# A change to a kernel

A Trainium2 kernel in Tile. Each change is traced through the code before it is run; then its result is given, and at the end why.

## The inputs

From the reference program:

~~~python
D_MODEL = 1024
BATCH = 1
SEQ = 1024
DEPTH = 2
CHUNK = 64
N_MIXERS = 2
N_S5_LAYERS = (DEPTH + 1) // 2
N_SGU_LAYERS = DEPTH // 2
BRANCH = D_MODEL
S5_GROUP = 16
S5_GROUPS = BRANCH // S5_GROUP
S5_STATE = 64
SGU_BLOCK = 128
SGU_HEADS = 8
SGU_HEAD_DIM = BRANCH // SGU_HEADS
RMS_EPS = 1e-6
LN_EPS = 1e-5
DT_MIN = 1e-3
DT_MAX = 1e-1
RE_CLIP = -1e-4
kernel_name = "hybrid_s5_gmlp_streaming_trunk"
_first_inputs = setup_inputs
_narrow_inputs = setup_inputs
~~~

## The kernel

This version passes the check below. Parts that the changes do not touch are left out, as marked.

~~~python
import math
from contextlib import ExitStack
import numpy as np
import concourse.bass as bass
import concourse.tile as tile
from concourse import mybir
from concourse.masks import make_identity
from concourse._compat import with_exitstack
F32 = mybir.dt.float32
F32R = mybir.dt.float32r
I32 = mybir.dt.int32
AF = mybir.ActivationFunctionType
ALU = mybir.AluOpType
PSUM = bass.MemoryType.PSUM
DRAM = bass.MemoryType.DRAM
P = 128
D = 1024
KT = D // P
G = 64
HG = 16
NS = 64
L = 8
NC = D // L
NH = NC - 1 + HG
HALF = 512
MAGIC = 12582912.0
START = 4
RATE = (25, 20)
LAG = {"tab": -1, "gen": 0, "pe": 1, "cs": 1, "in": 3, "state": 5, "toep": 6, "out": 8, "toep2": 2, "out2": 0}
DIRECT = 7
EARLY = 3
EC = 2
MMB = 4
PREP = 0
MINB = {"wn": 2, "b0": 2, "wt": 2, "cs": 2, "us": 2, "hh": 2}
RMS_EPS = 1e-6
LN_EPS = 1e-5
RE_CLIP = -1e-4
def split_const(value, bits, parts):
    out = []
    rest = value
    for _ in range(parts - 1):
        e = math.floor(math.log2(abs(rest)))
        q = 2.0 ** (e - bits + 1)
        c = math.floor(rest / q) * q
        out.append(c)
        rest -= c
    out.append(float(np.float32(rest)))
    return out
@with_exitstack
def trunk(ctx, tc, x, norm_g, final_g, s5_w_in, A_re, A_im, log_dt, B_re, B_im, C_re, C_im,
          s5_D, w_glu, b_glu, s5_w_out, sgu_w_in, ln_g, ln_b, w_s, b_s, sgu_w_out, out):
    nc = tc.nc
    V, S, GP, T, Q = nc.vector, nc.scalar, nc.gpsimd, nc.tensor, nc.sync
    x2 = x[0]
    o2 = out[0]
    const = ctx.enter_context(tc.tile_pool(name="const", bufs=1))
    wsp = ctx.enter_context(tc.tile_pool(name="ws", bufs=2))
    stp = ctx.enter_context(tc.tile_pool(name="st", bufs=2))
    smp = ctx.enter_context(tc.tile_pool(name="small", bufs=2))
    psp = ctx.enter_context(tc.tile_pool(name="ps", bufs=1, space=PSUM))
    drp = ctx.enter_context(tc.tile_pool(name="dr", bufs=1, space=DRAM))
    ident = const.tile([P, P], F32, name="ident")
    make_identity(nc, ident)
    def mmps():
        return psp.tile([P, HALF], F32, name="mm", tag="mm", bufs=MMB)
    aux_n = [0]
    def auxps():
        aux_n[0] += 1
        return psp.tile([P, HALF], F32, name="aux", tag="aux", bufs=8 - MMB)
    rawp = []
    raw_n = [0]
    def raw_tile(shape):
        raw_n[0] += 1
        return rawp[raw_n[0] % len(rawp)].tile(shape, F32, name="raw", tag="raw")
    def mm3(ps, a, b, first, last):
        (ah, al), (bh, bl) = a, b
        T.matmul(ps, lhsT=ah, rhs=bh, start=first, stop=False)
        T.matmul(ps, lhsT=ah, rhs=bl, start=False, stop=False)
        T.matmul(ps, lhsT=al, rhs=bh, start=False, stop=last)
    def sub_hi(eng, lo, src, hi):
        eng.tensor_tensor(lo, src, hi.bitcast(F32), ALU.subtract)
    def rsqrt(v, w=1):
        y, t, q = (smp.tile([P, w], F32, name=f"rs_{c}{w}") for c in "ytq")
        def square_by_v():
            if w == 1:
                V.scalar_tensor_tensor(t, y, y[:, 0:1], v, ALU.mult, ALU.mult)
            else:
                V.tensor_tensor(t, y, y, ALU.mult)
                V.tensor_tensor(t, t, v, ALU.mult)
        V.tensor_scalar(y.bitcast(I32), v.bitcast(I32), -0.5, 1597463007.0, ALU.mult, ALU.add)
        square_by_v()
        V.scalar_tensor_tensor(y, t, -3.0, y, ALU.add, ALU.mult)
        square_by_v()
        V.tensor_scalar(q, t, -0.01171875, 0.15625, ALU.mult, ALU.add)
        V.tensor_tensor(q, q, t, ALU.mult)
        V.scalar_tensor_tensor(y, q, -0.9375, y, ALU.add, ALU.mult)
        return y
    def load_w(src, col0, lo_eng=None, raw=None):
        if raw is None:
            raw = raw_tile([P, KT, P])
        Q.dma_start(raw, src[:, col0:col0 + P].rearrange("(k p) c -> p k c", p=P))
        hi = wsp.tile([P, KT, P], F32R, name="w_hi", tag="hi")
        lo = wsp.tile([P, KT, P], F32R, name="w_lo", tag="lo")
        S.activation(hi, raw, AF.Copy)
        sub_hi(lo_eng or V, lo, raw, hi)
        return hi, lo
    def project(ps, w, a, half):
        hi, lo = w
        mh, ml = a
        cs = slice(half * HALF, (half + 1) * HALF)
        for k in range(KT):
            mm3(ps, (hi[:, k], lo[:, k]), (mh(k)[:, cs], ml(k)[:, cs]), k == 0, k == KT - 1)
    def load_panel(src, col0, hi, lo, c0, lo_eng=None):
        for kc in range(KT // 2):
            raw = raw_tile([P, 2, HALF])
            Q.dma_start(raw, src[2 * kc * P:2 * (kc + 1) * P, col0:col0 + HALF].rearrange("(k p) c -> p k c", p=P))
            for i in range(2):
                h = hi(2 * kc + i)[:, c0:c0 + HALF]
                S.activation(h, raw[:, i], AF.Copy)
                sub_hi(lo_eng or V, lo(2 * kc + i)[:, c0:c0 + HALF], raw[:, i], h)
    def apply_panel(ps, a, n, hi, lo, c0):
        ahi, alo = a
        ns = slice(n * P, (n + 1) * P)
        for k in range(KT):
            mm3(ps, (ahi(k, ns), alo(k, ns)), (hi(k)[:, c0:c0 + HALF], lo(k)[:, c0:c0 + HALF]), k == 0, k == KT - 1)
    def cmul(eng, orr, oi, ar, ai, br, bi, t):
        eng.tensor_tensor(orr, ar, br, ALU.mult)
        eng.tensor_tensor(t, ai, bi, ALU.mult)
        eng.tensor_tensor(orr, orr, t, ALU.subtract)
        eng.tensor_tensor(oi, ar, bi, ALU.mult)
        eng.tensor_tensor(t, ai, br, ALU.mult)
        eng.tensor_tensor(oi, oi, t, ALU.add)
    A = ctx.enter_context(tc.tile_pool(name="A", bufs=1))
    ahi = A.tile([P, KT, D], F32R, name="ahi")
    alo = A.tile([P, KT, D], F32R, name="alo")
    def a_hi(k):
        return ahi[:, k]
    def a_lo(k):
        return alo[:, k]
    a_ops = (a_hi, a_lo)
    g0 = const.tile([P, KT], F32, name="g0")
    bglu = const.tile([P, KT], F32, name="bglu")
    rawp.append(ctx.enter_context(tc.tile_pool(name="raw1", bufs=1, side="right")))
    held_cm = tc.tile_pool(name="held", bufs=1)
    held = held_cm.__enter__()
    per_cm = tc.tile_pool(name="per", bufs=1, side="right")
    per = per_cm.__enter__()
    tmp_cm = tc.tile_pool(name="ptmp", bufs=1, side="right")
    ptmp = tmp_cm.__enter__()
    xp_cm = tc.tile_pool(name="xp", bufs=1, side="right")
    xp = xp_cm.__enter__()
    xh = [xp.tile([P, 4, D], F32, name=f"xh{h}") for h in range(2)]
    dr = [xp.tile([P, 4, P], F32, name=f"dr{h}") for h in range(2)]
    def load_x(half, b0, b1, c0, c1):
        Q.dma_start(xh[half][:, b0:b1, c0:c1],
                    x2[half * HALF + b0 * P:half * HALF + b1 * P, c0:c1].rearrange("(b p) c -> p b c", p=P))
    def x_norm(half):
        junk = xp.tile([P, D], F32, name="junk")
        ss, v = xp.tile([P, 4], F32, name=f"ss{half}"), xp.tile([P, 4], F32, name=f"v{half}")
        for b in range(4):
            S.activation(junk, xh[half][:, b], AF.Square, accum_out=ss[:, b:b + 1])
        V.tensor_scalar(v, ss, 1.0 / D, RMS_EPS, ALU.mult, ALU.add)
        r = rsqrt(v, 4)
        for b in range(4):
            V.tensor_scalar(dr[half][:, b], ident, r[:, b:b + 1], None, ALU.mult)
    def x_tiles(half, ks):
        for k in ks:
            ps = mmps() if half == 0 and 4 <= k < 7 else auxps()
            for b in range(4):
                T.matmul(ps[:, b * P:(b + 1) * P], lhsT=xh[half][:, b, k * P:(k + 1) * P], rhs=dr[half][:, b],
                         start=True, stop=True)
            hv = ahi[:, k, half * HALF:(half + 1) * HALF]
            S.activation(hv, ps, AF.Copy, scale=g0[:, k:k + 1])
            V.scalar_tensor_tensor(alo[:, k, half * HALF:(half + 1) * HALF], ps, g0[:, k:k + 1], hv.bitcast(F32),
                                   ALU.mult, ALU.subtract)
    n_tmp = [0]
    def tmp(shape=(P, G), dt=F32):
        n_tmp[0] += 1
        return ptmp.tile(list(shape), dt, name=f"t{n_tmp[0]}")
    anat = tmp((G, 4, NS))
    ldt = tmp()
    bn = tmp((P, G, HG))
    bs = tmp((P, G, HG))
    cnat = xp.tile([P, KT, 3, NS], F32, name="cnat")
    dskip = held.tile([P, KT], F32, name="dskip")
    kpad = [held.tile([P, (2 * L - 1) * HG], F32, name=f"kpad{i}") for i in range(2)]
    eyej = held.tile([P, HG], F32, name="eyej")
    def load_params():
        for r in range(2):
            Q.dma_start(anat[:, r], A_re[0])
            Q.dma_start(anat[:, 2 + r], A_im[0])
        Q.dma_start(ldt, log_dt[0].partition_broadcast(P))
        Q.dma_start(bn[0:NS], B_re[0].rearrange("g p h -> p g h"))
        Q.dma_start(bn[NS:P], B_im[0].rearrange("g p h -> p g h"))
        for i, src in enumerate((C_re, C_im, C_re)):
            Q.dma_start(cnat[:, :, i], src[0].rearrange("g h p -> (g h) p").rearrange("(t r) p -> r t p", r=P))
        Q.dma_start(bs[0:NS], bn[NS:P])
        Q.dma_start(bs[NS:P], bn[0:NS])
        Q.dma_start(dskip, s5_D[0].rearrange("(b p) -> p b", p=P))
    ar, ai = tmp(), tmp()
    def a_params():
        ps = auxps()
        T.transpose(ps[:, 0:G], anat[:, 0:2].rearrange("p a b -> p (a b)"), ident[0:G, 0:G])
        T.transpose(ps[:, G:2 * G], anat[:, 2:4].rearrange("p a b -> p (a b)"), ident[0:G, 0:G])
        V.tensor_scalar(ar, ps[:, 0:G], RE_CLIP, None, ALU.min)
        V.tensor_copy(ai, ps[:, G:2 * G])
    def s5_params():
        ts, stt, tt = V.tensor_scalar, V.scalar_tensor_tensor, V.tensor_tensor
# ... lines 210 to 249 left out
        ea = held.tile([P, 2, G], F32, name="ea")
# ... lines 251 to 254 left out
        tv = th[:, 0:G].rearrange("p (b u g) -> p b u g", u=2, g=4)
# ... lines 256 to 260 left out
        n, nh, nl, r = tmp(sh2), tmp(sh2), tmp(sh2), tmp(sh2)
# ... lines 262 to 301 left out
        eb = per.tile([P, 2, 32, 17], F32, name="eb")
        ea16 = per.tile([P, 2, 32, 8], F32, name="ea16")
        te = xp.tile([P, 32, 8], F32, name="te")
        for e, size, lo in ((eb, 17, G), (ea16, 8, G + 32)):
# ... lines 306 to 310 left out
            while k < size - 1:
# ... lines 312 to 316 left out
                k += w
        for kp in kpad:
            GP.memset(kp[:, 0:(L - 1) * HG], 0.0)
        tt(eyej, ident[:, 0:HG], ident[:, HG:2 * HG], ALU.add)
        for i in range(2, P // HG):
            tt(eyej, eyej, ident[:, i * HG:(i + 1) * HG], ALU.add)
        lp = tmp((P, 2, G, L))
        mu = tmp((P, 2, G, L))
        t1, tb = tmp(), tmp((P, G, 4))
        GP.memset(lp[:, 0, :, 0], 1.0)
        GP.memset(lp[:, 1, :, 0], 0.0)
# ... lines 328 to 330 left out
        den, nr, br, bi = tmp(), tmp(), tmp(), tmp()
# ... lines 332 to 363 left out
        b0, b1 = tmp((P, G, HG)), tmp((P, G, HG))
        shb = [P, G, HG]
        GP.tensor_tensor(b0, br.unsqueeze(2).broadcast_to(shb), bn, ALU.mult)
        GP.tensor_tensor(b1, bi.unsqueeze(2).broadcast_to(shb), bs, ALU.mult)
        GP.tensor_tensor(b0, b0, b1, ALU.add)
        Q.dma_start(b_d.rearrange("b p x -> p b x"), b0.rearrange("p (b g) h -> p b (g h)", g=8))
        return dict(dt=dskip, ea=ea, eb=eb, ea16=ea16)
    sg_d = [drp.tile([P, D], F32, name=f"sg_d{i}") for i in range(8)]
    p_d = [drp.tile([P, D], F32, name=f"p_d{i}") for i in range(8)]
    x1_d = [drp.tile([P, D], F32, name=f"x1_d{i}") for i in range(8)]
    u_d = [drp.tile([8, HG, L, NC], F32, name=f"u_d{i}") for i in range(8)]
    y_d = [drp.tile([8, HG, L, NC], F32, name=f"y_d{i}") for i in range(8)]
    t_d = [drp.tile([8, HG, L, P], F32, name=f"t_d{i}") for i in range(8)]
    g_d = drp.tile([KT, P, 6 * P], F32, name="g_d")
    b_d = drp.tile([KT, P, P], F32, name="b_d")
    in_w, in_st = {}, {}
    def in_mm(i, half):
        ps = mmps()
        project(ps, in_w[i], a_ops, half)
        return ps
    def in_out(i, half, ps):
        if half == 0:
            in_st[i] = stp.tile([P, D], F32, name="stage", tag="st")
        st = in_st[i]
        hs = slice(half * HALF, (half + 1) * HALF)
        if i < 8:
            V.tensor_copy(st.rearrange("p (m c) -> p m c", m=L)[:, ::-1, half * 64:(half + 1) * 64],
                          ps.rearrange("p (c m) -> p m c", m=L))
        else:
            S.activation(st[:, hs], ps, AF.Silu)
        if half == 1:
            if i < 8:
                S.dma_start(u_d[i].rearrange("g j m c -> (g j) (m c)"), st)
            else:
                S.dma_start(sg_d[i - 8], st)
    def in_half(i, half):
        in_out(i, half, in_mm(i, half))
    warm = smp.tile([P, 1], F32, name="warm")
    GP.memset(warm, 0.0)
    S.activation(warm, warm, AF.Square)
    for b in range(4):
        load_x(0, b, b + 1, 0, D)
    Q.dma_start(g0, norm_g[0].rearrange("(k p) -> p k", p=P))
    in_w[0] = load_w(s5_w_in[0], 0)
    load_x(1, 0, 2, 0, D)
    load_x(1, 2, 4, 0, D)
    in_w[1] = load_w(s5_w_in[0], P, raw=xp.tile([P, KT, P], F32, name="raw_x"))
    load_params()
    Q.dma_start(bglu, b_glu[0].rearrange("(k p) -> p k", p=P))
    x_norm(0)
    x_tiles(0, range(KT))
    p00 = in_mm(0, 0)
    x_norm(1)
    a_params()
    in_out(0, 0, p00)
    in_half(1, 0)
    x_tiles(1, range(KT))
    p01 = in_mm(0, 1)
    in_out(0, 1, p01)
    in_w[2] = load_w(s5_w_in[0], 2 * P, GP)
    in_half(1, 1)
    prm = s5_params()
    xp_cm.__exit__(None, None, None)
    tmp_cm.__exit__(None, None, None)
    wk_cm = tc.tile_pool(name="wk", bufs=1, reuse_waits="tile")
    wk = wk_cm.__enter__()
    gen_cm = tc.tile_pool(name="gen", bufs=1, side="right", reuse_waits="tile")
    wg = gen_cm.__enter__()
    UG = 4
    U4 = [P, UG, NC]
    tabs, wns, wts, xns, b0s, css, ksb, tts, us, ysb, hhs, gps = ({} for _ in range(12))
    def gen_tab(b):
        e = wg.tile([P, 2, UG, 8, 16], F32, name="e", bufs=nb["e"])
        sh = [P, UG, 8, 16]
        b_r, b_i = (prm["eb"][:, i, b * UG:(b + 1) * UG, 0:16].unsqueeze(2).broadcast_to(sh) for i in range(2))
        a_r, a_i = (prm["ea16"][:, i, b * UG:(b + 1) * UG].unsqueeze(3).broadcast_to(sh) for i in range(2))
        t = wg.tile(sh, F32, name="et")
        cmul(GP, e[:, 0], e[:, 1], a_r, a_i, b_r, b_i, t)
        tabs[b] = e.rearrange("p r g a b -> p r g (a b)")
    def load_g(b):
        gps[b] = wg.tile([P, 6 * P], F32, name="gp", bufs=nb["gp"])
        Q.dma_start(gps[b], g_d[b])
        b0s[b] = wk.tile([P, 8, HG], F32, name="b0", bufs=nb["b0"])
        Q.dma_start(b0s[b].rearrange("p g h -> p (g h)"), b_d[b])
    def gen(u):
        os_ = slice((u % 2) * UG, (u % 2) * UG + UG)
        sh = [P, UG, HG, L]
        tmpv = wg.tile(sh, F32, name="gtmp")
        g = gps[u // 2]
        ca, cb, bn, bs = (g[:, i * P:(i + 1) * P].rearrange("p (g h) -> p g h", h=HG)[:, os_] for i in range(4))
        lp, mu = ([g[:, i * P + r * 64:i * P + (r + 1) * 64].rearrange("p (g l) -> p g l", l=L)[:, os_] for r in range(2)]
                  for i in (4, 5))
        def outer(dst, pw, first, second):
            V.tensor_tensor(dst, pw[0].unsqueeze(2).broadcast_to(sh), first.unsqueeze(3).broadcast_to(sh), ALU.mult)
            V.tensor_tensor(tmpv, pw[1].unsqueeze(2).broadcast_to(sh), second.unsqueeze(3).broadcast_to(sh), ALU.mult)
            V.tensor_tensor(dst, dst, tmpv, ALU.add)
        wns[u] = wg.tile(sh, F32, name="wn", bufs=nb["wn"])
        outer(wns[u], mu, bn, bs)
        xns[u] = wk.tile(sh, F32, name="xn", bufs=nb["xn"])
        outer(xns[u], lp, ca, cb)
    def gen_pe(u):
        wn = wns[u]
        ps = auxps()
        for i in range(UG):
            T.transpose(ps[:, i * P:(i + 1) * P], wn[:, i].rearrange("p j m -> p (j m)"), ident)
        wt = wk.tile([P, UG, P], F32, name="wt", bufs=nb["wt"])
        S.activation(wt.rearrange("p g c -> p (g c)"), ps, AF.Copy)
        wts[u] = wt
        if u // 2 >= DIRECT:
            b, o = u // 2, (u % 2) * UG
            ps = auxps()
            for i in range(UG):
                T.matmul(ps[:, i * HG:(i + 1) * HG], lhsT=xns[u][:, i].rearrange("p h d -> p (h d)"), rhs=b0s[b][:, o + i],
                         start=True, stop=True)
            if o == 0:
                ksb[b] = wk.tile([P, 8, HG], F32, name="ksb", bufs=nb["ksb"])
            S.activation(ksb[b][:, o:o + UG].rearrange("p g j -> p (g j)"), ps[:, 0:UG * HG], AF.Copy)
    def load_cs(u):
        b = u // 2
        r0 = (u % 2) * NS
        cs_ = css[u] = wk.tile([P, 2, UG, NC], F32, name="cs", bufs=nb["cs"])
        for r in range(2):
            Q.dma_start(cs_[r * NS:(r + 1) * NS], tabs[b][r0:r0 + NS])
    def gen_toep(b):
        kp = kpad[b % 2]
        ps = auxps()
        T.transpose(ps[:, 0:P], ksb[b].rearrange("p g j -> p (g j)"), ident)
        kv = kp[:, (L - 1) * HG:]
        S.activation(kv.rearrange("p (d h) -> p h d", h=HG), ps[:, 0:P].rearrange("p (h d) -> p h d", d=L), AF.Copy)
        V.scalar_tensor_tensor(kv[:, 0:HG], eyej, prm["dt"][:, b:b + 1], kv[:, 0:HG], ALU.mult, ALU.add)
        Q.dma_start(t_d[b].rearrange("g j m x -> (g j) m x"),
                    bass.AP(kp.tensor, kp.offset, [kp.ap[0], (HG, L), (1, P)]))
        traw = wk.tile([P, 8, P], F32, name="traw", bufs=1)
        Q.dma_start(traw, t_d[b].rearrange("g j m x -> (j m) g x"))
        tts[b] = wk.tile([P, 8, HG, L], F32, name="toep", bufs=nb["toep"])
        for q in range(2):
            S.activation(tts[b][:, q * UG:(q + 1) * UG],
                         traw[:, q * UG:(q + 1) * UG].rearrange("p g (l h) -> p g h l", h=HG), AF.Copy)
    def ssm_in(u):
        b, o = u // 2, (u % 2) * UG
        us[u] = wk.tile(U4, F32, name="us", bufs=nb["us"])
        Q.dma_start(us[u], u_d[b][o:o + UG].rearrange("g j m c -> (j m) g c"))
        wt, uu = wts[u], us[u]
        co, si = css[u][:, 0], css[u][:, 1]
        ps = auxps()
        for i in range(UG):
            T.matmul(ps[:, i * P:(i + 1) * P], lhsT=wt[:, i], rhs=uu[:, i], start=True, stop=True)
        s0 = wk.tile(U4, F32, name="s0", bufs=2)
        s1 = wk.tile(U4, F32, name="s1", bufs=2)
        pv = ps.rearrange("p (g c) -> p g c", g=UG)
        S.activation(s1[0:NS], pv[NS:P], AF.Copy)
        S.activation(s1[NS:P], pv[0:NS], AF.Copy, scale=-1.0)
        S.activation(s0, pv, AF.Copy)
        GP.tensor_tensor(s1, s1, si, ALU.mult)
        GP.tensor_tensor(s0, s0, co, ALU.mult)
        V.tensor_tensor(s0, s0, s1, ALU.add)
        gg = s0
        for i in range(UG):
            g = u * UG + i
            V.tensor_tensor_scan(gg[:, i], prm["ea"][:, 1, g:g + 1].to_broadcast([P, NC]), s0[:, i], 0.0,
                                 ALU.mult, ALU.add)
        gw = s1
        S.activation(gw[0:NS], gg[NS:P], AF.Copy, scale=-1.0)
        S.activation(gw[NS:P], gg[0:NS], AF.Copy)
        hh = hhs[u] = wk.tile([P, UG, NH], F32, name="hh", bufs=nb["hh"])
        if b < DIRECT:
            S.activation(hh[:, :, NC - 1:NH], b0s[b][:, o:o + UG], AF.Copy)
        hv = hh[:, :, 0:NC - 1]
        GP.tensor_tensor(hv, gg[:, :, 0:NC - 1], co[:, :, 0:NC - 1], ALU.mult)
        V.tensor_tensor(gw, gw, si, ALU.mult)
        V.tensor_tensor(hv, hv, gw[:, :, 0:NC - 1], ALU.add)
    def state_out(u):
        b, o = u // 2, (u % 2) * UG
        xn, hh = xns[u], hhs[u]
        ysb[u] = wk.tile(U4, F32, name="ysb", bufs=nb["ysb"])
        merged = b < DIRECT
        if merged and o == 0:
            ksb[b] = wk.tile([P, 8, HG], F32, name="ksb", bufs=nb["ksb"])
        nh = NH if merged else NC - 1
        GP.memset(ysb[u][:, :, 0:1], 0.0)
        for q in range(2):
            ps = auxps()
            for i in range(2):
                T.matmul(ps[:, i * nh:(i + 1) * nh], lhsT=xn[:, 2 * q + i].rearrange("p h d -> p (h d)"), rhs=hh[:, 2 * q + i, 0:nh],
                         start=True, stop=True)
            pv = ps[:, 0:2 * nh].rearrange("p (g c) -> p g c", c=nh)
            if merged:
                S.activation(ksb[b][:, o + 2 * q:o + 2 * q + 2], pv[:, :, NC - 1:NH], AF.Copy)
            S.activation(ysb[u][:, 2 * q:2 * q + 2, 1:NC], pv[:, :, 0:NC - 1], AF.Copy)
    def ssm_out(u):
        b, o = u // 2, (u % 2) * UG
        tt_, uu, yy = tts[b], us[u], ysb[u].rearrange("p g c -> p (g c)")
        ps = auxps()
        for i in range(UG):
            T.matmul(ps[:, i * P:(i + 1) * P], lhsT=tt_[:, o + i].rearrange("p h l -> p (h l)"), rhs=uu[:, i], start=True, stop=True)
        V.tensor_tensor(yy, ps, yy, ALU.add)
        S.dma_start(y_d[b][o:o + UG].rearrange("g h l c -> (h l) g c"), ysb[u])
    todo = []
    for i in range(2, 16):
        todo.append((2 * i, 0, "w", i + 1))
        for half in range(2):
            todo.append((2 * i + half, 3, "half", (i, half)))
    for u in range(16):
        t0 = START + u * RATE[0] // RATE[1]
        tb = START + (u - u % 2) * RATE[0] // RATE[1]
        todo.append((t0 + LAG["gen"], 6, "gen", u))
        todo.append((t0 + LAG["pe"], 5, "pe", u))
        todo.append((t0 + LAG["cs"], 5.5, "cs", u))
        todo.append((t0 + LAG["in"], 1, "in", u))
        todo.append((t0 + LAG["state"], 4, "state", u))
        to = max(t0 + LAG["state"], START + (u | 1) * RATE[0] // RATE[1] + LAG["toep2"] + 1) + LAG["out2"]
        todo.append((START + (u | 1) * RATE[0] // RATE[1] + LAG["out"] if u // 2 < DIRECT else to, 4.5, "out", u))
        if u % 2 == 0:
            todo.append((t0 + LAG["tab"], 7, "tab", u // 2))
            todo.append((t0 - 1, 6, "gp", u // 2))
        else:
            todo.append((t0 + LAG["toep" if u // 2 < DIRECT else "toep2"], 2, "toep", u // 2))
    t_gen = START + 15 * RATE[0] // RATE[1] + max(LAG["pe"], LAG["cs"])
    todo.append((t_gen, 8, "shut", None))
    for k in range(EARLY):
        todo.append((max([t_gen] + [e[0] for e in todo if e[2:] == ("out", 2 * k + 1)]) + PREP, 9, "prep", k))
    todo.sort(key=lambda e: e[:2])
    when = {(e[2], e[3]): n for n, e in enumerate(todo)}
    def most(start, end, count):
        spans = [(when[start(i)], when[end(i)]) for i in range(count)]
        return max(sum(1 for a, b in spans if a <= t <= b) for t in range(len(todo)))
    nb = {
        "wn": most(lambda u: ("gen", u), lambda u: ("pe", u), 16),
        "b0": most(lambda b: ("gp", b), lambda b: ("in", 2 * b + 1), 8),
        "xn": most(lambda u: ("gen", u), lambda u: ("state", u), 16),
        "wt": most(lambda u: ("pe", u), lambda u: ("in", u), 16),
        "gp": most(lambda b: ("gp", b), lambda b: ("gen", 2 * b + 1), 8),
        "e": most(lambda b: ("tab", b), lambda b: ("cs", 2 * b + 1), 8),
        "cs": most(lambda u: ("cs", u), lambda u: ("in", u), 16),
        "hh": most(lambda u: ("in", u), lambda u: ("state", u), 16),
        "ksb": most(lambda b: ("state" if b < DIRECT else "pe", 2 * b), lambda b: ("toep", b), 8),
        "toep": most(lambda b: ("toep", b), lambda b: ("out", 2 * b + 1), 8),
        "us": most(lambda u: ("in", u), lambda u: ("out", u), 16),
        "ysb": most(lambda u: ("state", u), lambda u: ("out", u), 16),
    }
    for t in nb:
        nb[t] = max(nb[t], MINB.get(t, 1))
    def put_w(i):
        in_w[i] = load_w(s5_w_in[0], i * P) if i < 16 else load_w(w_glu[0], 0)
    b_pool, bh, bl = [], {}, {}
    c_n = [0]
    def ctile(dt=F32, shape=(P, D)):
        c_n[0] += 1
        i = c_n[0] % (8 if len(b_pool) > 1 else EC)
        return b_pool[0 if i < EC else 1].tile(list(shape), dt, name="c", tag=f"c{i}")
    def btile(k, kind, dt=F32R, shape=(P, D)):
        return b_pool[0 if k < EARLY else 1].tile(list(shape), dt, name=f"{kind}{k}", tag=f"{kind}{k}")
    def b_hi(k):
        return bh[k]
    def b_lo(k):
        return bl[k]
    def open_b(_=None):
        gen_cm.__exit__(None, None, None)
        per_cm.__exit__(None, None, None)
        b_pool.append(ctx.enter_context(tc.tile_pool(name="B0", bufs=1, side="right", reuse_waits="tile")))
    def prep(k):
        yt = ctile()
        Q.dma_start(yt, y_d[k].rearrange("g h l c -> (g h) (l c)"))
        gt = ctile()
        bh[k], bl[k] = btile(k, "hi"), btile(k, "lo")
        for half in range(2):
            hs = slice(half * HALF, (half + 1) * HALF)
            gy = gt[:, hs]
            S.activation(gy.rearrange("p (c l) -> p c l", l=L),
                         yt.rearrange("p (l c) -> p c l", l=L)[:, half * 64:(half + 1) * 64], AF.Gelu_apprx_tanh)
            V.tensor_copy(bh[k][:, hs], gy)
            sub_hi(V, bl[k][:, hs], gy, bh[k][:, hs])
        sgt = ctile()
        Q.dma_start(sgt, sg_d[k])
        V.tensor_tensor(sgt, gt, sgt, ALU.mult)
        Q.dma_start(p_d[k], sgt)
    run = {"shut": open_b, "prep": prep, "w": put_w, "half": lambda a: in_half(*a), "gen": gen, "pe": gen_pe, "state": state_out, "cs": load_cs, "gp": load_g, "in": ssm_in, "out": ssm_out,
           "tab": gen_tab, "toep": gen_toep}
    for e in todo:
        run[e[2]](e[3])
    wk_cm.__exit__(None, None, None)
    held_cm.__exit__(None, None, None)
    b_pool.append(ctx.enter_context(tc.tile_pool(name="B1", bufs=1, side="right", reuse_waits="tile")))
    late = ctx.enter_context(tc.tile_pool(name="late", bufs=1, side="right", reuse_waits="tile"))
    rawp.append(ctx.enter_context(tc.tile_pool(name="raw2", bufs=1, side="right", reuse_waits="tile")))
    w_next = in_w[16]
    for k in range(EARLY, KT):
        prep(k)
    b_ops = (b_hi, b_lo)
    for i in range(KT):
        w = w_next
        if i < KT - 1:
            w_next = load_w(w_glu[0], (i + 1) * P)
        sig, yv = ctile(), ctile()
        Q.dma_start(yv, p_d[i])
        for half in range(2):
# ... lines 660 to 666 left out
    gb = late.tile([P, D], F32, name="gb")
    Q.dma_start(gb, norm_g[1].partition_broadcast(P))
    def aslice(k, ns):
        return ahi[:, k, ns]
    def alslice(k, ns):
        return alo[:, k, ns]
    x1 = []
    sq = late.tile([P, 2, KT], F32, name="sq")
    ms = late.tile([P, KT], F32, name="ms")
    def first_half():
        V.tensor_scalar(ms, sq[:, 0], 1.0 / D, RMS_EPS, ALU.mult, ALU.add)
    def second_half(n):
        v = smp.tile([P, 1], F32, name="var")
        V.scalar_tensor_tensor(v, sq[:, 1, n:n + 1], 1.0 / D, ms[:, n:n + 1], ALU.mult, ALU.add)
        return v
# ... lines 682 to 686 left out
    def turn(n):
        for q in range(2):
            ps = auxps()
            for i in range(4):
                T.transpose(ps[:, i * P:(i + 1) * P], xrs[n][:, (q * 4 + i) * P:(q * 4 + i + 1) * P], ident)
            pv = ps.rearrange("p (k c) -> p k c", k=4)
            hv = ahi[:, q * 4:(q + 1) * 4, n * P:(n + 1) * P]
            S.activation(hv, pv, AF.Copy)
            sub_hi(V, alo[:, q * 4:(q + 1) * 4, n * P:(n + 1) * P], pv, hv)
    for half in range(2):
        hs = slice(half * HALF, (half + 1) * HALF)
# ... lines 698 to 702 left out
        for n in range(KT):
# ... lines 704 to 706 left out
            xr = stp.tile([P, D], F32, name="xr", tag="st")
# ... lines 708 to 720 left out
    def u_half(h, half):
        ps = mmps()
        project(ps, ws_l[h], a_ops, half)
        S.activation(us_[h][:, half * HALF:(half + 1) * HALF], ps, AF.Gelu_apprx_tanh)
# ... lines 725 to 731 left out
        for half in range(2):
            u_half(h, half)
    wtm = late.tile([P, 8, P], F32, name="wtm")
    wsn = stp.tile([P, 8, P], F32, name="wsn", tag="st")
    Q.dma_start(wsn, w_s[0].rearrange("h t s -> t h s"))
    GP.affine_select(wsn, wsn, pattern=[[0, 8], [-1, P]], compare_op=ALU.is_ge, fill=0.0, base=0, channel_multiplier=1)
    for q in range(2):
        ps = auxps()
# ... lines 740 to 742 left out
    lng = stp.tile([P, D], F32, name="lng", tag="st")
    lnb = stp.tile([P, D], F32, name="lnb", tag="st")
    Q.dma_start(lng, ln_g[0].partition_broadcast(P))
    Q.dma_start(lnb, ln_b[0].partition_broadcast(P))
    stats = [late.tile([P, 8, 6], F32, name=f"stats{n}") for n in range(8)]
    for half in range(2):
# ... lines 749 to 758 left out
        for n in range(KT):
# ... lines 760 to 768 left out
            if half == 1:
                mv = smp.tile([P, 2], F32, name="mv")
                V.bn_aggr(mv, stats[n])
                v = smp.tile([P, 1], F32, name="var")
# ... lines 773 to 778 left out
    bsb_ = late.tile([P, D], F32, name="bsb", tag="bsb")
# ... lines 780 to 789 left out
        for half in range(2):
# ... lines 791 to 805 left out
    gb2 = late.tile([P, D], F32, name="gb2", tag="gb")
# ... lines 807 to 811 left out
    for half in range(2):
        hs = slice(half * HALF, (half + 1) * HALF)
# ... lines 814 to 816 left out
        for n in range(KT):
# ... lines 818 to 820 left out
            xr = stp.tile([P, D], F32, name="xo", tag="st")
# ... lines 822 to 832 left out
_INS = ["x", "norm_g", "final_g", "s5_w_in", "s5_A_re", "s5_A_im", "s5_log_dt", "s5_B_re", "s5_B_im", "s5_C_re",
        "s5_C_im", "s5_D", "s5_w_glu", "s5_b_glu", "s5_w_out", "sgu_w_in", "sgu_ln_g", "sgu_ln_b", "sgu_w_s", "sgu_b_s",
        "sgu_w_out"]
def kernel(**inputs):
# ... lines 837 to 843 left out
    for name in _INS:
        a = _np.ascontiguousarray(inputs[name])
        arrays[f"in_{name}"] = a
        args.append(nc.dram_tensor(f"in_{name}", a.shape, _mybir.dt.from_np(a.dtype), kind="ExternalInput").ap())
    args.append(nc.dram_tensor("out_0", (1, D, D), F32, kind="ExternalOutput").ap())
# ... lines 849 to 853 left out
~~~

## The check

Each version is built for the chip and then run in the instruction-level simulator with its race detector on. The run must end, and the outputs must be finite and agree with the reference within bounds. A version can fail by a data race, a semaphore race, a deadlock, NaN or inf, wrong values, a read of memory that it has not written, or a refusal by the build. The simulator fills memory that was never written with NaN and refuses most reads of bytes that still belong to an earlier tile. Tile gives a tile its slot at its first write; tiles of one tag take their slots in the order in which the code first writes them, while other ready work may be reordered; a deadlock over slots is found when the kernel is built.

## Change 1, to the kernel above

~~~diff
--- before.py
+++ after.py
@@ -21,18 +21,16 @@
 NS = 64
 L = 8
 NC = D // L
-NH = NC - 1 + HG
 HALF = 512
 MAGIC = 12582912.0
 START = 4
 RATE = (25, 20)
-LAG = {"tab": -1, "gen": 0, "pe": 1, "cs": 1, "in": 3, "state": 5, "toep": 6, "out": 8, "toep2": 2, "out2": 0}
-DIRECT = 7
+LAG = {"tab": -1, "gen": 0, "pe": 1, "toep": 2, "cs": 1, "in": 3, "out": 5}
+JR = 32
 EARLY = 3
 EC = 2
-MMB = 4
 PREP = 0
-MINB = {"wn": 2, "b0": 2, "wt": 2, "cs": 2, "us": 2, "hh": 2}
+MINB = {"wn": 2, "b0": 2, "wt": 2, "cs": 2, "us": 2, "hh": 2, "toep": 2}
 RMS_EPS = 1e-6
 LN_EPS = 1e-5
 RE_CLIP = -1e-4
@@ -62,12 +60,14 @@
     drp = ctx.enter_context(tc.tile_pool(name="dr", bufs=1, space=DRAM))
     ident = const.tile([P, P], F32, name="ident")
     make_identity(nc, ident)
+    banks, bank_n = {"mm": [0, 1], "aux": [2, 3, 4, 5, 6, 7]}, {}
+    def bank(kind):
+        n = bank_n[kind] = bank_n.get(kind, -1) + 1
+        return psp.tile([P, HALF], F32, name=kind, tag=f"bank{banks[kind][n % len(banks[kind])]}")
     def mmps():
-        return psp.tile([P, HALF], F32, name="mm", tag="mm", bufs=MMB)
-    aux_n = [0]
+        return bank("mm")
     def auxps():
-        aux_n[0] += 1
-        return psp.tile([P, HALF], F32, name="aux", tag="aux", bufs=8 - MMB)
+        return bank("aux")
     rawp = []
     raw_n = [0]
     def raw_tile(shape):
@@ -151,10 +151,21 @@
     xp_cm = tc.tile_pool(name="xp", bufs=1, side="right")
     xp = xp_cm.__enter__()
     xh = [xp.tile([P, 4, D], F32, name=f"xh{h}") for h in range(2)]
-    dr = [xp.tile([P, 4, P], F32, name=f"dr{h}") for h in range(2)]
+    rb = held.tile([P, D], F32, name="rb")
+    ones = xp.tile([P, P], F32, name="ones")
+    GP.memset(ones, 1.0)
     def load_x(half, b0, b1, c0, c1):
         Q.dma_start(xh[half][:, b0:b1, c0:c1],
                     x2[half * HALF + b0 * P:half * HALF + b1 * P, c0:c1].rearrange("(b p) c -> p b c", p=P))
+    def x_tiles(half, ks):
+        for k in ks:
+            ps = auxps()
+            for b in range(4):
+                T.transpose(ps[:, b * P:(b + 1) * P], xh[half][:, b, k * P:(k + 1) * P], ident)
+            hv = ahi[:, k, half * HALF:(half + 1) * HALF]
+            S.activation(hv, ps, AF.Copy, scale=g0[:, k:k + 1])
+            V.scalar_tensor_tensor(alo[:, k, half * HALF:(half + 1) * HALF], ps, g0[:, k:k + 1], hv.bitcast(F32),
+                                   ALU.mult, ALU.subtract)
     def x_norm(half):
         junk = xp.tile([P, D], F32, name="junk")
         ss, v = xp.tile([P, 4], F32, name=f"ss{half}"), xp.tile([P, 4], F32, name=f"v{half}")
@@ -162,18 +173,12 @@
             S.activation(junk, xh[half][:, b], AF.Square, accum_out=ss[:, b:b + 1])
         V.tensor_scalar(v, ss, 1.0 / D, RMS_EPS, ALU.mult, ALU.add)
         r = rsqrt(v, 4)
+        ps = auxps()
         for b in range(4):
-            V.tensor_scalar(dr[half][:, b], ident, r[:, b:b + 1], None, ALU.mult)
-    def x_tiles(half, ks):
-        for k in ks:
-            ps = mmps() if half == 0 and 4 <= k < 7 else auxps()
-            for b in range(4):
-                T.matmul(ps[:, b * P:(b + 1) * P], lhsT=xh[half][:, b, k * P:(k + 1) * P], rhs=dr[half][:, b],
-                         start=True, stop=True)
-            hv = ahi[:, k, half * HALF:(half + 1) * HALF]
-            S.activation(hv, ps, AF.Copy, scale=g0[:, k:k + 1])
-            V.scalar_tensor_tensor(alo[:, k, half * HALF:(half + 1) * HALF], ps, g0[:, k:k + 1], hv.bitcast(F32),
-                                   ALU.mult, ALU.subtract)
+            dr = xp.tile([P, P], F32, name="dr", tag="dr", bufs=2)
+            V.tensor_scalar(dr, ident, r[:, b:b + 1], None, ALU.mult)
+            T.matmul(ps[:, b * P:(b + 1) * P], lhsT=ones, rhs=dr, start=True, stop=True)
+        S.activation(rb[:, half * HALF:(half + 1) * HALF], ps, AF.Copy)
     n_tmp = [0]
     def tmp(shape=(P, G), dt=F32):
         n_tmp[0] += 1
@@ -183,7 +188,7 @@
     bn = tmp((P, G, HG))
     bs = tmp((P, G, HG))
     cnat = xp.tile([P, KT, 3, NS], F32, name="cnat")
-    dskip = held.tile([P, KT], F32, name="dskip")
+    dskip = held.tile([P, 16], F32, name="dskip")
     kpad = [held.tile([P, (2 * L - 1) * HG], F32, name=f"kpad{i}") for i in range(2)]
     eyej = held.tile([P, HG], F32, name="eyej")
     def load_params():
@@ -197,7 +202,8 @@
             Q.dma_start(cnat[:, :, i], src[0].rearrange("g h p -> (g h) p").rearrange("(t r) p -> r t p", r=P))
         Q.dma_start(bs[0:NS], bn[NS:P])
         Q.dma_start(bs[NS:P], bn[0:NS])
-        Q.dma_start(dskip, s5_D[0].rearrange("(b p) -> p b", p=P))
+        for i in range(4):
+            Q.dma_start(dskip[i * JR:i * JR + HG], s5_D[0].rearrange("(u g j) -> g j u", g=4, j=HG)[i])
     ar, ai = tmp(), tmp()
     def a_params():
         ps = auxps()
@@ -317,9 +323,9 @@
                 k += w
         for kp in kpad:
             GP.memset(kp[:, 0:(L - 1) * HG], 0.0)
-        tt(eyej, ident[:, 0:HG], ident[:, HG:2 * HG], ALU.add)
-        for i in range(2, P // HG):
-            tt(eyej, eyej, ident[:, i * HG:(i + 1) * HG], ALU.add)
+        tt(eyej, ident[:, 0:HG], ident[:, JR:JR + HG], ALU.add)
+        for i in range(2, P // JR):
+            tt(eyej, eyej, ident[:, i * JR:i * JR + HG], ALU.add)
         lp = tmp((P, 2, G, L))
         mu = tmp((P, 2, G, L))
         t1, tb = tmp(), tmp((P, G, 4))
@@ -361,21 +367,23 @@
                 o = i * P + r * 8 * L
                 Q.dma_start(g_d[:, :, o:o + 8 * L].rearrange("b p x -> p b x"),
                             src[:, r].rearrange("p (b g) l -> p b (g l)", g=8))
-        b0, b1 = tmp((P, G, HG)), tmp((P, G, HG))
+        b0, b1 = tmp((P, G, JR)), tmp((P, G, HG))
         shb = [P, G, HG]
-        GP.tensor_tensor(b0, br.unsqueeze(2).broadcast_to(shb), bn, ALU.mult)
+        bv = b0[:, :, 0:HG]
+        GP.memset(b0[:, :, HG:JR], 0.0)
+        GP.tensor_tensor(bv, br.unsqueeze(2).broadcast_to(shb), bn, ALU.mult)
         GP.tensor_tensor(b1, bi.unsqueeze(2).broadcast_to(shb), bs, ALU.mult)
-        GP.tensor_tensor(b0, b0, b1, ALU.add)
+        GP.tensor_tensor(bv, bv, b1, ALU.add)
         Q.dma_start(b_d.rearrange("b p x -> p b x"), b0.rearrange("p (b g) h -> p b (g h)", g=8))
         return dict(dt=dskip, ea=ea, eb=eb, ea16=ea16)
     sg_d = [drp.tile([P, D], F32, name=f"sg_d{i}") for i in range(8)]
-    p_d = [drp.tile([P, D], F32, name=f"p_d{i}") for i in range(8)]
     x1_d = [drp.tile([P, D], F32, name=f"x1_d{i}") for i in range(8)]
     u_d = [drp.tile([8, HG, L, NC], F32, name=f"u_d{i}") for i in range(8)]
     y_d = [drp.tile([8, HG, L, NC], F32, name=f"y_d{i}") for i in range(8)]
-    t_d = [drp.tile([8, HG, L, P], F32, name=f"t_d{i}") for i in range(8)]
+    t_d = [drp.tile([4, JR, L, P], F32, name=f"t_d{i}") for i in range(16)]
+    p_d = [drp.tile([P, D], F32, name=f"p_d{i}") for i in range(8)]
     g_d = drp.tile([KT, P, 6 * P], F32, name="g_d")
-    b_d = drp.tile([KT, P, P], F32, name="b_d")
+    b_d = drp.tile([KT, P, 8 * JR], F32, name="b_d")
     in_w, in_st = {}, {}
     def in_mm(i, half):
         ps = mmps()
@@ -387,9 +395,10 @@
         st = in_st[i]
         hs = slice(half * HALF, (half + 1) * HALF)
         if i < 8:
-            V.tensor_copy(st.rearrange("p (m c) -> p m c", m=L)[:, ::-1, half * 64:(half + 1) * 64],
-                          ps.rearrange("p (c m) -> p m c", m=L))
+            V.tensor_tensor(st.rearrange("p (m c) -> p m c", m=L)[:, ::-1, half * 64:(half + 1) * 64],
+                            ps.rearrange("p (c m) -> p m c", m=L), rb[:, hs].rearrange("p (c m) -> p m c", m=L), ALU.mult)
         else:
+            V.tensor_tensor(ps, ps, rb[:, hs], ALU.mult)
             S.activation(st[:, hs], ps, AF.Silu)
         if half == 1:
             if i < 8:
@@ -402,23 +411,25 @@
     GP.memset(warm, 0.0)
     S.activation(warm, warm, AF.Square)
     for b in range(4):
-        load_x(0, b, b + 1, 0, D)
+        load_x(0, b, b + 1, 0, HALF)
     Q.dma_start(g0, norm_g[0].rearrange("(k p) -> p k", p=P))
     in_w[0] = load_w(s5_w_in[0], 0)
+    load_x(0, 0, 2, HALF, D)
+    load_x(0, 2, 4, HALF, D)
+    in_w[1] = load_w(s5_w_in[0], P, raw=xp.tile([P, KT, P], F32, name="raw_x"))
     load_x(1, 0, 2, 0, D)
     load_x(1, 2, 4, 0, D)
-    in_w[1] = load_w(s5_w_in[0], P, raw=xp.tile([P, KT, P], F32, name="raw_x"))
     load_params()
     Q.dma_start(bglu, b_glu[0].rearrange("(k p) -> p k", p=P))
-    x_norm(0)
     x_tiles(0, range(KT))
     p00 = in_mm(0, 0)
-    x_norm(1)
     a_params()
+    x_norm(0)
     in_out(0, 0, p00)
     in_half(1, 0)
     x_tiles(1, range(KT))
     p01 = in_mm(0, 1)
+    x_norm(1)
     in_out(0, 1, p01)
     in_w[2] = load_w(s5_w_in[0], 2 * P, GP)
     in_half(1, 1)
@@ -431,7 +442,8 @@
     wg = gen_cm.__enter__()
     UG = 4
     U4 = [P, UG, NC]
-    tabs, wns, wts, xns, b0s, css, ksb, tts, us, ysb, hhs, gps = ({} for _ in range(12))
+    tabs, wns, wts, xns, b0s, css, tts, us, hhs, gps, gqs = ({} for _ in range(11))
+    banks.update(aux=[2, 3], rot=[4, 5], gq=[6], tv=[7])
     def gen_tab(b):
         e = wg.tile([P, 2, UG, 8, 16], F32, name="e", bufs=nb["e"])
         sh = [P, UG, 8, 16]
@@ -443,121 +455,94 @@
     def load_g(b):
         gps[b] = wg.tile([P, 6 * P], F32, name="gp", bufs=nb["gp"])
         Q.dma_start(gps[b], g_d[b])
-        b0s[b] = wk.tile([P, 8, HG], F32, name="b0", bufs=nb["b0"])
+        gqs[b] = bank("gq")
+        S.activation(gqs[b][:, 0:2 * P], gps[b][:, 4 * P:6 * P], AF.Copy)
+        b0s[b] = wk.tile([P, 8, JR], F32, name="b0", bufs=nb["b0"])
         Q.dma_start(b0s[b].rearrange("p g h -> p (g h)"), b_d[b])
     def gen(u):
         os_ = slice((u % 2) * UG, (u % 2) * UG + UG)
         sh = [P, UG, HG, L]
-        tmpv = wg.tile(sh, F32, name="gtmp")
-        g = gps[u // 2]
+        g, gq = gps[u // 2], gqs[u // 2]
         ca, cb, bn, bs = (g[:, i * P:(i + 1) * P].rearrange("p (g h) -> p g h", h=HG)[:, os_] for i in range(4))
-        lp, mu = ([g[:, i * P + r * 64:i * P + (r + 1) * 64].rearrange("p (g l) -> p g l", l=L)[:, os_] for r in range(2)]
-                  for i in (4, 5))
+        lp, mu = ([gq[:, i * P + r * 64:i * P + (r + 1) * 64].rearrange("p (g l) -> p g l", l=L)[:, os_] for r in range(2)]
+                  for i in (0, 1))
         def outer(dst, pw, first, second):
+            tv = bank("tv").rearrange("p (g h l) -> p g h l", g=UG, h=HG)
             V.tensor_tensor(dst, pw[0].unsqueeze(2).broadcast_to(sh), first.unsqueeze(3).broadcast_to(sh), ALU.mult)
-            V.tensor_tensor(tmpv, pw[1].unsqueeze(2).broadcast_to(sh), second.unsqueeze(3).broadcast_to(sh), ALU.mult)
-            V.tensor_tensor(dst, dst, tmpv, ALU.add)
+            V.tensor_tensor(tv, pw[1].unsqueeze(2).broadcast_to(sh), second.unsqueeze(3).broadcast_to(sh), ALU.mult)
+            V.tensor_tensor(dst, tv, dst, ALU.add)
         wns[u] = wg.tile(sh, F32, name="wn", bufs=nb["wn"])
         outer(wns[u], mu, bn, bs)
         xns[u] = wk.tile(sh, F32, name="xn", bufs=nb["xn"])
         outer(xns[u], lp, ca, cb)
     def gen_pe(u):
-        wn = wns[u]
+        wn, o = wns[u], (u % 2) * UG
         ps = auxps()
         for i in range(UG):
             T.transpose(ps[:, i * P:(i + 1) * P], wn[:, i].rearrange("p j m -> p (j m)"), ident)
         wt = wk.tile([P, UG, P], F32, name="wt", bufs=nb["wt"])
         S.activation(wt.rearrange("p g c -> p (g c)"), ps, AF.Copy)
         wts[u] = wt
-        if u // 2 >= DIRECT:
-            b, o = u // 2, (u % 2) * UG
-            ps = auxps()
-            for i in range(UG):
-                T.matmul(ps[:, i * HG:(i + 1) * HG], lhsT=xns[u][:, i].rearrange("p h d -> p (h d)"), rhs=b0s[b][:, o + i],
-                         start=True, stop=True)
-            if o == 0:
-                ksb[b] = wk.tile([P, 8, HG], F32, name="ksb", bufs=nb["ksb"])
-            S.activation(ksb[b][:, o:o + UG].rearrange("p g j -> p (g j)"), ps[:, 0:UG * HG], AF.Copy)
+        ps = auxps()
+        for i in range(UG):
+            T.matmul(ps[i * JR:(i + 1) * JR, 0:P], lhsT=b0s[u // 2][:, o + i], rhs=xns[u][:, i].rearrange("p h d -> p (h d)"),
+                     start=True, stop=True)
+        kp = kpad[u % 2]
+        kv = kp[:, (L - 1) * HG:]
+        S.activation(kv.rearrange("p (d h) -> p h d", h=HG), ps[:, 0:P].rearrange("p (h d) -> p h d", d=L), AF.Copy)
+        V.scalar_tensor_tensor(kv[:, 0:HG], eyej, prm["dt"][:, u:u + 1], kv[:, 0:HG], ALU.mult, ALU.add)
+        Q.dma_start(t_d[u].rearrange("g j m x -> (g j) m x"),
+                    bass.AP(kp.tensor, kp.offset, [kp.ap[0], (HG, L), (1, P)]))
     def load_cs(u):
         b = u // 2
         r0 = (u % 2) * NS
         cs_ = css[u] = wk.tile([P, 2, UG, NC], F32, name="cs", bufs=nb["cs"])
         for r in range(2):
             Q.dma_start(cs_[r * NS:(r + 1) * NS], tabs[b][r0:r0 + NS])
-    def gen_toep(b):
-        kp = kpad[b % 2]
-        ps = auxps()
-        T.transpose(ps[:, 0:P], ksb[b].rearrange("p g j -> p (g j)"), ident)
-        kv = kp[:, (L - 1) * HG:]
-        S.activation(kv.rearrange("p (d h) -> p h d", h=HG), ps[:, 0:P].rearrange("p (h d) -> p h d", d=L), AF.Copy)
-        V.scalar_tensor_tensor(kv[:, 0:HG], eyej, prm["dt"][:, b:b + 1], kv[:, 0:HG], ALU.mult, ALU.add)
-        Q.dma_start(t_d[b].rearrange("g j m x -> (g j) m x"),
-                    bass.AP(kp.tensor, kp.offset, [kp.ap[0], (HG, L), (1, P)]))
-        traw = wk.tile([P, 8, P], F32, name="traw", bufs=1)
-        Q.dma_start(traw, t_d[b].rearrange("g j m x -> (j m) g x"))
-        tts[b] = wk.tile([P, 8, HG, L], F32, name="toep", bufs=nb["toep"])
-        for q in range(2):
-            S.activation(tts[b][:, q * UG:(q + 1) * UG],
-                         traw[:, q * UG:(q + 1) * UG].rearrange("p g (l h) -> p g h l", h=HG), AF.Copy)
+    def gen_toep(u):
+        traw = wk.tile([P, UG, P], F32, name="traw", bufs=2)
+        Q.dma_start(traw, t_d[u][:, 0:HG].rearrange("g j m x -> j m g x"))
+        tts[u] = wk.tile([P, UG, HG, L], F32, name="toep", bufs=nb["toep"])
+        S.activation(tts[u], traw.rearrange("p g (l h) -> p g h l", h=HG), AF.Copy)
     def ssm_in(u):
         b, o = u // 2, (u % 2) * UG
         us[u] = wk.tile(U4, F32, name="us", bufs=nb["us"])
         Q.dma_start(us[u], u_d[b][o:o + UG].rearrange("g j m c -> (j m) g c"))
         wt, uu = wts[u], us[u]
         co, si = css[u][:, 0], css[u][:, 1]
-        ps = auxps()
+        ps = bank("rot")
         for i in range(UG):
             T.matmul(ps[:, i * P:(i + 1) * P], lhsT=wt[:, i], rhs=uu[:, i], start=True, stop=True)
-        s0 = wk.tile(U4, F32, name="s0", bufs=2)
         s1 = wk.tile(U4, F32, name="s1", bufs=2)
+        gg = wk.tile(U4, F32, name="gg", bufs=2)
         pv = ps.rearrange("p (g c) -> p g c", g=UG)
         S.activation(s1[0:NS], pv[NS:P], AF.Copy)
         S.activation(s1[NS:P], pv[0:NS], AF.Copy, scale=-1.0)
-        S.activation(s0, pv, AF.Copy)
         GP.tensor_tensor(s1, s1, si, ALU.mult)
-        GP.tensor_tensor(s0, s0, co, ALU.mult)
-        V.tensor_tensor(s0, s0, s1, ALU.add)
-        gg = s0
+        V.tensor_tensor(pv, pv, co, ALU.mult)
+        V.tensor_tensor(pv, pv, s1, ALU.add)
         for i in range(UG):
             g = u * UG + i
-            V.tensor_tensor_scan(gg[:, i], prm["ea"][:, 1, g:g + 1].to_broadcast([P, NC]), s0[:, i], 0.0,
+            V.tensor_tensor_scan(gg[:, i], prm["ea"][:, 1, g:g + 1].to_broadcast([P, NC]), pv[:, i], 0.0,
                                  ALU.mult, ALU.add)
-        gw = s1
+        gw = bank("rot").rearrange("p (g c) -> p g c", g=UG)
         S.activation(gw[0:NS], gg[NS:P], AF.Copy, scale=-1.0)
         S.activation(gw[NS:P], gg[0:NS], AF.Copy)
-        hh = hhs[u] = wk.tile([P, UG, NH], F32, name="hh", bufs=nb["hh"])
-        if b < DIRECT:
-            S.activation(hh[:, :, NC - 1:NH], b0s[b][:, o:o + UG], AF.Copy)
-        hv = hh[:, :, 0:NC - 1]
-        GP.tensor_tensor(hv, gg[:, :, 0:NC - 1], co[:, :, 0:NC - 1], ALU.mult)
+        hh = hhs[u] = wk.tile(U4, F32, name="hh", bufs=nb["hh"])
+        GP.tensor_tensor(hh, gg, co, ALU.mult)
         V.tensor_tensor(gw, gw, si, ALU.mult)
-        V.tensor_tensor(hv, hv, gw[:, :, 0:NC - 1], ALU.add)
-    def state_out(u):
-        b, o = u // 2, (u % 2) * UG
-        xn, hh = xns[u], hhs[u]
-        ysb[u] = wk.tile(U4, F32, name="ysb", bufs=nb["ysb"])
-        merged = b < DIRECT
-        if merged and o == 0:
-            ksb[b] = wk.tile([P, 8, HG], F32, name="ksb", bufs=nb["ksb"])
-        nh = NH if merged else NC - 1
-        GP.memset(ysb[u][:, :, 0:1], 0.0)
-        for q in range(2):
-            ps = auxps()
-            for i in range(2):
-                T.matmul(ps[:, i * nh:(i + 1) * nh], lhsT=xn[:, 2 * q + i].rearrange("p h d -> p (h d)"), rhs=hh[:, 2 * q + i, 0:nh],
-                         start=True, stop=True)
-            pv = ps[:, 0:2 * nh].rearrange("p (g c) -> p g c", c=nh)
-            if merged:
-                S.activation(ksb[b][:, o + 2 * q:o + 2 * q + 2], pv[:, :, NC - 1:NH], AF.Copy)
-            S.activation(ysb[u][:, 2 * q:2 * q + 2, 1:NC], pv[:, :, 0:NC - 1], AF.Copy)
+        V.tensor_tensor(hh, gw, hh, ALU.add)
     def ssm_out(u):
         b, o = u // 2, (u % 2) * UG
-        tt_, uu, yy = tts[b], us[u], ysb[u].rearrange("p g c -> p (g c)")
+        tt_, uu, xn, hh = tts[u], us[u], xns[u], hhs[u]
         ps = auxps()
         for i in range(UG):
-            T.matmul(ps[:, i * P:(i + 1) * P], lhsT=tt_[:, o + i].rearrange("p h l -> p (h l)"), rhs=uu[:, i], start=True, stop=True)
-        V.tensor_tensor(yy, ps, yy, ALU.add)
-        S.dma_start(y_d[b][o:o + UG].rearrange("g h l c -> (h l) g c"), ysb[u])
+            T.matmul(ps[:, i * P:(i + 1) * P], lhsT=tt_[:, i].rearrange("p h l -> p (h l)"), rhs=uu[:, i], start=True, stop=False)
+            T.matmul(ps[:, i * P + 1:(i + 1) * P], lhsT=xn[:, i].rearrange("p h d -> p (h d)"), rhs=hh[:, i, 0:NC - 1],
+                     start=False, stop=True)
+        ysb = wk.tile(U4, F32, name="ysb", bufs=2)
+        S.activation(ysb.rearrange("p g c -> p (g c)"), ps, AF.Copy)
+        S.dma_start(y_d[b][o:o + UG].rearrange("g h l c -> (h l) g c"), ysb)
     todo = []
     for i in range(2, 16):
         todo.append((2 * i, 0, "w", i + 1))
@@ -565,19 +550,11 @@
             todo.append((2 * i + half, 3, "half", (i, half)))
     for u in range(16):
         t0 = START + u * RATE[0] // RATE[1]
-        tb = START + (u - u % 2) * RATE[0] // RATE[1]
-        todo.append((t0 + LAG["gen"], 6, "gen", u))
-        todo.append((t0 + LAG["pe"], 5, "pe", u))
-        todo.append((t0 + LAG["cs"], 5.5, "cs", u))
-        todo.append((t0 + LAG["in"], 1, "in", u))
-        todo.append((t0 + LAG["state"], 4, "state", u))
-        to = max(t0 + LAG["state"], START + (u | 1) * RATE[0] // RATE[1] + LAG["toep2"] + 1) + LAG["out2"]
-        todo.append((START + (u | 1) * RATE[0] // RATE[1] + LAG["out"] if u // 2 < DIRECT else to, 4.5, "out", u))
+        for what, rank in (("gen", 6), ("pe", 5), ("toep", 2), ("cs", 5.5), ("in", 1), ("out", 4.5)):
+            todo.append((t0 + LAG[what], rank, what, u))
         if u % 2 == 0:
             todo.append((t0 + LAG["tab"], 7, "tab", u // 2))
             todo.append((t0 - 1, 6, "gp", u // 2))
-        else:
-            todo.append((t0 + LAG["toep" if u // 2 < DIRECT else "toep2"], 2, "toep", u // 2))
     t_gen = START + 15 * RATE[0] // RATE[1] + max(LAG["pe"], LAG["cs"])
     todo.append((t_gen, 8, "shut", None))
     for k in range(EARLY):
@@ -589,22 +566,20 @@
         return max(sum(1 for a, b in spans if a <= t <= b) for t in range(len(todo)))
     nb = {
         "wn": most(lambda u: ("gen", u), lambda u: ("pe", u), 16),
-        "b0": most(lambda b: ("gp", b), lambda b: ("in", 2 * b + 1), 8),
-        "xn": most(lambda u: ("gen", u), lambda u: ("state", u), 16),
+        "b0": most(lambda b: ("gp", b), lambda b: ("pe", 2 * b + 1), 8),
+        "xn": most(lambda u: ("gen", u), lambda u: ("out", u), 16),
         "wt": most(lambda u: ("pe", u), lambda u: ("in", u), 16),
         "gp": most(lambda b: ("gp", b), lambda b: ("gen", 2 * b + 1), 8),
         "e": most(lambda b: ("tab", b), lambda b: ("cs", 2 * b + 1), 8),
         "cs": most(lambda u: ("cs", u), lambda u: ("in", u), 16),
-        "hh": most(lambda u: ("in", u), lambda u: ("state", u), 16),
-        "ksb": most(lambda b: ("state" if b < DIRECT else "pe", 2 * b), lambda b: ("toep", b), 8),
-        "toep": most(lambda b: ("toep", b), lambda b: ("out", 2 * b + 1), 8),
+        "hh": most(lambda u: ("in", u), lambda u: ("out", u), 16),
+        "toep": most(lambda u: ("toep", u), lambda u: ("out", u), 16),
         "us": most(lambda u: ("in", u), lambda u: ("out", u), 16),
-        "ysb": most(lambda u: ("state", u), lambda u: ("out", u), 16),
     }
     for t in nb:
         nb[t] = max(nb[t], MINB.get(t, 1))
     def put_w(i):
-        in_w[i] = load_w(s5_w_in[0], i * P) if i < 16 else load_w(w_glu[0], 0)
+        in_w[i] = load_w(s5_w_in[0], i * P, GP) if i < 16 else load_w(w_glu[0], 0)
     b_pool, bh, bl = [], {}, {}
     c_n = [0]
     def ctile(dt=F32, shape=(P, D)):
@@ -637,7 +612,7 @@
         Q.dma_start(sgt, sg_d[k])
         V.tensor_tensor(sgt, gt, sgt, ALU.mult)
         Q.dma_start(p_d[k], sgt)
-    run = {"shut": open_b, "prep": prep, "w": put_w, "half": lambda a: in_half(*a), "gen": gen, "pe": gen_pe, "state": state_out, "cs": load_cs, "gp": load_g, "in": ssm_in, "out": ssm_out,
+    run = {"shut": open_b, "prep": prep, "w": put_w, "half": lambda a: in_half(*a), "gen": gen, "pe": gen_pe, "cs": load_cs, "gp": load_g, "in": ssm_in, "out": ssm_out,
            "tab": gen_tab, "toep": gen_toep}
     for e in todo:
         run[e[2]](e[3])
@@ -650,6 +625,7 @@
     for k in range(EARLY, KT):
         prep(k)
     b_ops = (b_hi, b_lo)
+    banks.update(mm=[0, 1, 2, 3], aux=[4, 5, 6, 7])
     for i in range(KT):
         w = w_next
         if i < KT - 1:
~~~

### Trace

**1. Hunks.**
- Constants: `NH`, `DIRECT`, `MMB` go; `JR = 32`; new `LAG`, `MINB["toep"]`.
- `bank()`: PSUM tags `bank0..7`, one slot each.
- `rb` [P,D] in `held`, `ones` in `xp`; `x_tiles` transposes; `x_norm` fills `rb`.
- `dskip` [P,16], four DMAs of 16 partitions; `eyej` at stride 32.
- `b0` padded to 32; `t_d` 16×[4,32,8,128]; `b_d` wider.
- `in_out` multiplies by `rb`; loads and norms reordered.
- Banks become aux [2,3], rot [4,5], gq [6], tv [7]; `load_g` and `gen` use PSUM.
- `gen_pe` builds K per unit; `gen_toep` per unit.
- `ssm_in` works in PSUM; `state_out` merges into `ssm_out`.
- Schedule, `nb`, `put_w` with GP, later banks.

**2. Norm moved behind the projection.** `lhsT=ones, rhs=dr` gives `ps[m, b*P+t] = r[t,b]` on every partition, so `rb[:, half*512+token]` holds the token's factor. The factor is per token, so it commutes with the projection. `x_norm(0)` precedes `in_out(0,0)` and `x_norm(1)` precedes `in_out(0,1)`. `xh[0]` is covered by columns 0:512 for b=0..3 plus 512:1024 for blocks 0:2 and 2:4. `rb` uses the same `(c m)` view as `ps`. Each `in_out` op has one PSUM input. `held` stays open until after the todo loop.

**3. mm banks.** `p00` takes bank0 and `in_half(1,0)` bank1. `p01` takes bank0 after `in_out(0,0,p00)` has read it. The aux tiles between them use banks 2..7. Eight tags of 2 KiB fill the eight banks exactly.

**4. Schedule.** t0 = 4+u·25//20 gives 4,5,6,7,9,10,11,12,14,…,22.
- `gq` has one slot. gp(0) is at (3,6), gen(1) at (5,6), gp(1) at (5,6). The sort is stable and u=1 is appended before u=2, so gen(1) precedes gp(1).
- gp(2) at 8 follows gen(3) at 7. gp(7): u=14, t0=21, time 20, tied with gen(13) at 20 and appended later. No slot cycle arises.
- `tv` is written and consumed inside `outer`.
- rot: `ps` is always bank4 and `gw` always bank5, both finished within `ssm_in`.
- toep(u) at t0+2 follows pe(u) at t0+1.
- in(0) at 7 needs `u_d[0]`, written earlier. in(4) at 12 needs `u_d[2]`, written at 5. in(14) at 24 needs `u_d[7]`, written at 15.
- `shut` is at (23,8), after pe(15) at (23,5) and cs(15) at (23,5.5). Later events use only `wk` and `held`.

**5. PSUM operand legality.**
- `outer`: first op reads `lp`/`mu` from PSUM plus an SBUF input; second does the same and writes PSUM `tv`; third reads `tv` plus SBUF `dst`.
- `ssm_in`: `pv·co`, `pv+s1`, `gw·si`, `gw+hh` and the scan each take one PSUM tensor, within the limit the Trainium skill ("PSUM — Partial Sum Buffer") sets for VectorE.
- GpSimd touches only `s1`, `si`, `hh`, `gg`, `co`, and `raw`/`hi`/`lo` in `load_w`, all SBUF.
- `gqs[:, 0:256]` is written and reads stay below 256: i=1, r=1 ends at 128+128.

**6. `ssm_out` accumulation.** For i=0 the `start=True` matmul writes columns 0:128 and the second adds into 1:128, where the bits were just set. For i=1, `start=True` clears the bank's bits only after group 0's last matmul, since matmuls complete in program order, and the data stays. Column i·128 keeps the Toeplitz term alone, matching the old `memset` of `ysb[:, :, 0:1]`. No group is open across another's start.

**7. K matmul in `gen_pe`.** The outputs are `ps[0:32]`, `[32:64]`, `[64:96]`, `[96:128]`; the same PSUM page allows column tiles in disjoint quadrants of one bank. `lhsT` is [128,32] with columns 16:32 zeroed by `GP.memset(b0[:, :, HG:JR], 0.0)`, so rows 16..31 of each quadrant are 0. The result is `out[j,(h d)]`, the layout the old transpose gave per group. All 128 partitions of `ps[:, 0:P]` are written before the copy.

**8. `eyej` and `dskip` values.** `eyej[p,h] = Σ_{i<4} ident[p, 32i+h]` is 1 for p=32i+h with h<16, else 0. `dskip[32i+j, u] = D[u·64+i·16+j]`, the channel of group 4u+i. The old index b·128+g·16+j with b=u//2 and g=(u%2)·4+i agrees.

**9. Who writes every byte of `dskip` that is read?** The only writes are `dskip[i * JR:i * JR + HG]`: partitions 0:16, 32:48, 64:80, 96:112. No printed memset covers 16:32, 48:64, 80:96, 112:128. The old single DMA covered all 128 partitions. The read is `prm["dt"][:, u:u + 1]`, with `dt=dskip`, over all 128 partitions as the pointer scalar of the `scalar_tensor_tensor`. At pe(0), time 5, column 0 of partition 16 has no writer. Parts of `s5_params` are left out; `dskip` appears in its printed lines only in the return, and the diff adds no fill there.

**10. What those bytes are and where they go.** `held` is opened once, at the start, before any pool has closed, and `dskip` is its slot's first tenant. The bytes are therefore never-written memory, filled with NaN, not an earlier tile's data.
- On partition 16, `eyej` is 0, and 0·NaN + 0 = NaN would land in `kp[16, 112:128]`.
- The DMA copies all 128 partitions into `t_d[u]`, so rows j=16..31 of each group would carry NaN.
- `gen_toep` reads `t_d[u][:, 0:HG]`, rows j=0..15 only. The NaN rows never reach `traw`.
- The next use of `kp` overwrites `kv` on all partitions and repeats the same pattern; lanes do not mix.

The outputs would stay finite, but the read of unwritten SBUF happens on every schedule.

**11. `traw` DMA.** The source `"g j m x -> j m g x"` on the slice has shape [16,8,4,128] and the destination [128,4,128]. Strides: j is 1024, m is 128, g is 32768 elements. j and m merge (8·128 = 1024) into 128 rows in (j m) order, matching `us`. The element counts are 65536 on both sides. Whether the builder accepts a four-dim view against a three-dim tile, the Trainium skill does not say.

**12. Space.** `rb` adds 4 KiB per partition, `b0` in `ptmp` 4 KiB and `ones` 0.5 KiB; `dr` falls from 4 KiB to 1 KiB. In `wk`, `ksb`, `s0` and half-size `toep`/`traw` offset `gg` and the longer life of `xn` and `hh`. `gtmp` leaves `wg`. The total cannot be formed from the printed lines.

**13. Weighing.** Slots, banks, accumulation and indices close at steps 2–8. The one fault certain on every schedule is step 9: 64 partitions of `dskip` are read at the first `gen_pe` without a writer. The check lists such a read as a failure. It may surface as the NaN in `kp` and `t_d` instead, or pass unnoticed because the slice `[:, 0:HG]` drops those rows. A build refusal over the `traw` shapes or space is possible but not shown. The forecast is a read of unwritten memory at `prm["dt"][:, u:u + 1]`.

Verdict before the run: it reads memory that it has not written, or goes out of bounds (chance of passing: 30 in 100).

### Result

The version read memory that it had not written, or went out of bounds.

~~~text
RuntimeError: Attempt to read data for sbuf tensor dskip_109 (id: 20) accessed memory that's partially uninitialized
~~~

## Why change 1 failed

Another version passed the same check. Against the failing version (the hunks that bear on the fault; one other is left out):

~~~diff
--- before.py
+++ after.py
@@ -202,6 +202,7 @@
             Q.dma_start(cnat[:, :, i], src[0].rearrange("g h p -> (g h) p").rearrange("(t r) p -> r t p", r=P))
         Q.dma_start(bs[0:NS], bn[NS:P])
         Q.dma_start(bs[NS:P], bn[0:NS])
+        GP.memset(dskip, 0.0)
         for i in range(4):
             Q.dma_start(dskip[i * JR:i * JR + HG], s5_D[0].rearrange("(u g j) -> g j u", g=4, j=HG)[i])
     ar, ai = tmp(), tmp()
~~~

The change reshapes `dskip` to [P, 16] and loads it with four DMAs into `dskip[i * JR:i * JR + HG]`: partitions 0:16, 32:48, 64:80 and 96:112. The other 64 partitions have no writer. In the passing kernel one DMA, `s5_D[0].rearrange("(b p) -> p b", p=P)`, filled all 128.

The message names the tensor, not the instruction. The reader is likely the only printed one: `prm["dt"][:, u:u + 1]`, the per-partition scalar of the `scalar_tensor_tensor` in `gen_pe`, which spans 128 partitions and first runs for u = 0. The deciding rule, which the message bears out: a VectorE read of SBUF is refused when part of its range is unwritten, whether or not the value matters later.

`GP.memset(dskip, 0.0)` ahead of the four DMAs gives every byte a writer, so the unwritten read is really gone. It changes only rows that are discarded.

By the code only the checker objects (chip not run). The Trainium skill ("VectorE: DVE Perf Modes") describes the partition lanes as independent, so stale values stay in rows j = 16..31 of each group of `t_d[u]`, and `gen_toep` reads only `t_d[u][:, 0:HG]`.

The trace in hindsight. Step 9 decided it, with the right cause; the absence of a fill in the left-out lines of `s5_params` was inferred, and the message confirms it.

Three false statements, all harmless:
- Step 4, "Later events use only `wk` and `held`": later `half`, `w` and `prep` events also use `stp`, `wsp`, `raw1` and `B0`. None uses the closed `gen` or `per` pools.
- Step 5, "GpSimd touches only `s1`, `si`, `hh`, `gg`, `co`…": it also writes `ones`, `b0`, `kpad`, and `e` in `gen_tab`, all SBUF.
- Step 12, "half-size `toep`/`traw` offset `gg` and the longer life of `xn` and `hh`": `traw` goes from one 4 KiB buffer to two of 2 KiB, which saves nothing. `xn` and `hh` still end at t0+5 (rank 4 before, 4.5 now), so their slot counts do not grow, and `hh` shrinks from 143 to 128 columns per group. Step 12 rests no verdict on this.

The result settles step 13's doubt: the read is refused outright, neither unnoticed nor surfacing as NaN. The build accepted the `traw` view and the space; that DMA's values are not shown by this run.

To carry over. When a change pads a partition layout (16 live rows at a stride of 32), list the partitions that each load writes and compare them with the partitions that each reader spans, per-partition scalars included. A zero multiplier or a later slice that drops the padding rows does not excuse a VectorE read in the simulator.
